# A change to a kernel

A Trainium2 kernel in Tile. Each change is traced through the code before it is run; then its result is given, and at the end why.

## The inputs

From the reference program:

~~~python
D_MODEL = 1024
BATCH = 1
SEQ = 256
DEPTH = 2
N_A = DEPTH // 2
N_B = DEPTH - N_A
N_HEADS = 8
HEAD_DIM = D_MODEL // (2 * N_HEADS)
V_DIM = 2 * HEAD_DIM
CONV_WIDTH = 3
N_GROUPS = 4
EXPERTS_PER_GROUP = 4
N_EXPERTS = N_GROUPS * EXPERTS_PER_GROUP
TOP_K = 2
D_EXPERT = D_MODEL // 2
Q_BLOCK = 128
EPS = 1e-6
NEG_INF = -1e30
kernel_name = "yoco_shortconv_diffattn_hmoe_adaln"
_drawn_inputs = setup_inputs
def setup_inputs(seed: int = 0) -> dict:
    key = jax.random.key(seed)
    ks = iter(jax.random.split(key, 40))
    D = D_MODEL
    f32 = jnp.float32
    def nrm(shape, s):
        return jax.random.normal(next(ks), shape, f32) * s
    return {
        "x": nrm((BATCH, SEQ, D), 1.0),
        "c": nrm((BATCH, D), 1.0),
        "mod_w": nrm((DEPTH, D, 6 * D), 0.5 * D ** -0.5),
        "mod_b": nrm((DEPTH, 6 * D), 0.02),
        "norm_mix_g": 1.0 + nrm((DEPTH, D), 0.02),
        "norm_ffn_g": 1.0 + nrm((DEPTH, D), 0.02),
        "conv_in_w": nrm((N_A, D, 3 * D), D ** -0.5),
        "conv_w": nrm((N_A, CONV_WIDTH, D), CONV_WIDTH ** -0.5),
        "conv_b": nrm((N_A, D), 0.02),
        "conv_out_w": nrm((N_A, D, D), D ** -0.5),
        "kv_mod_w": nrm((D, 2 * D), 0.5 * D ** -0.5),
        "kv_mod_b": nrm((2 * D,), 0.02),
        "kv_norm_g": 1.0 + nrm((D,), 0.02),
        "kv_w": nrm((D, 2 * D), D ** -0.5),
        "q_w": nrm((N_B, D, D), D ** -0.5),
        "lam_q1": nrm((N_B, HEAD_DIM), 0.1),
        "lam_k1": nrm((N_B, HEAD_DIM), 0.1),
        "lam_q2": nrm((N_B, HEAD_DIM), 0.1),
        "lam_k2": nrm((N_B, HEAD_DIM), 0.1),
        "subln_g": 1.0 + nrm((N_B, V_DIM), 0.02),
        "o_w": nrm((N_B, D, D), D ** -0.5),
        "router_group_w": nrm((DEPTH, D, N_GROUPS), D ** -0.5),
        "router_group_b": nrm((DEPTH, N_GROUPS), 0.01),
        "router_exp_w": nrm((DEPTH, D, N_EXPERTS), D ** -0.5),
        "router_exp_b": nrm((DEPTH, N_EXPERTS), 0.01),
        "exp_w1": nrm((DEPTH, N_EXPERTS, D, D_EXPERT), D ** -0.5),
        "exp_w3": nrm((DEPTH, N_EXPERTS, D, D_EXPERT), D ** -0.5),
        "exp_w2": nrm((DEPTH, N_EXPERTS, D_EXPERT, D), D_EXPERT ** -0.5),
        "final_norm_g": 1.0 + nrm((D,), 0.02),
    }
def setup_inputs(seed=0):
    import zlib
    import numpy as np
    out = dict(_drawn_inputs(seed))
    spreads = {}
    factors = {'norm_mix_g': 3.212,
     'norm_ffn_g': 3.769,
     'conv_b': 6.073,
     'kv_mod_b': 5.704,
     'kv_norm_g': 8.0,
     'lam_q1': 4.506,
     'lam_k1': 5.762,
     'lam_q2': 4.751,
     'lam_k2': 8.0,
     'subln_g': 7.807,
     'router_group_b': 6.49,
     'router_exp_b': 7.587,
     'final_norm_g': 2.743}
    for name, (base, spread) in spreads.items():
        noise = np.random.default_rng([zlib.crc32(name.encode()), seed]).standard_normal(out[name].shape)
        drawn = base * np.exp(spread * noise) if base else spread * noise
        out[name] = __import__('jax').numpy.asarray(drawn.astype(out[name].dtype))
    for name, factor in factors.items():
        out[name] = (out[name] * factor).astype(out[name].dtype)
    return out
~~~

## The kernel

This version passes the check below. Parts that the changes do not touch are left out, as marked.

~~~python
import math
from contextlib import ExitStack
import concourse.bass as bass
import concourse.tile as tile
from concourse import mybir
from concourse._compat import with_exitstack
from concourse.masks import make_identity
F32 = mybir.dt.float32
FR = mybir.dt.float32r
BF16 = mybir.dt.bfloat16
I32 = mybir.dt.int32
ALU = mybir.AluOpType
AF = mybir.ActivationFunctionType
AX = mybir.AxisListType
PSUM = bass.MemoryType.PSUM
D = 1024
S = 256
K = 8
NH = 8
NE = 16
CAP = 64
EPS = 1e-6
LAMBDA_INIT = 0.8 - 0.6 * math.exp(-0.3)
NW = 15
NT = 10
LA = 3
OV = 3, 6
@with_exitstack
def tile_yoco_trunk(ctx: ExitStack, tc: tile.TileContext,
# ... lines 30 to 34 left out
    PE, V, A, G = nc.tensor, nc.vector, nc.scalar, nc.gpsimd
    const = ctx.enter_context(tc.tile_pool(name="const", bufs=1))
    wp = ctx.enter_context(tc.tile_pool(name="wp", bufs=NW))
    bigp = ctx.enter_context(tc.tile_pool(name="bigp", bufs=4))
    rowp = ctx.enter_context(tc.tile_pool(name="rowp", bufs=2))
    p2k = ctx.enter_context(tc.tile_pool(name="p2k", bufs=NT))
    p1 = ctx.enter_context(tc.tile_pool(name="p1", bufs=1))
    sm = ctx.enter_context(tc.tile_pool(name="sm", bufs=1))
    acc = ctx.enter_context(tc.tile_pool(name="acc", bufs=7, space=PSUM))
    gvp = ctx.enter_context(tc.tile_pool(name="gvp", bufs=1, space=PSUM))
    ctx.enter_context(tc.manual_schedule())
    def ps(name):
        return acc.tile([128, 512], F32, name=name, tag="acc")
    def hi_part(hi, a):
        A.activation(hi, a, AF.Copy)
    def lo_part(eng, lo, a, hi):
        eng.tensor_tensor(lo, a, hi.bitcast(F32), op=ALU.subtract)
    def t2k(name, dt=F32, n=512):
        return p2k.tile([128, n], dt, name=name, tag="t2k")
    def pk(w):
        return w.rearrange("(p k) f -> p k f", p=128)
    def kp(w):
        return w.rearrange("(k p) f -> p k f", p=128)
    def half(h):
        return slice(512 * h, 512 * h + 512)
    stream = []
    def add(*ks, n=2):
        for i in range(n):
            for key, src in ks:
                m = src.shape[1] // n
                stream.append((key, i * m, src[:, i * m:i * m + m]))
    def vecs(key, n=8):
        src, i = vec_src[key], vec_at.setdefault(key, 0)
        for k in range(i, i + n):
            stream.append((("vec",) + key, k, pk(src)[:, k:k + 1]))
        vec_at[key] = i + n
    vec_src = {("mod", l, i): mod_w[l][:, 2048 * i:2048 * i + 2048] for l in range(2) for i in range(3)}
    vec_src["kvm", 0, 0] = kv_mod_w
    vec_at = {}
    def pair(l, n, last=False):
        es = (2 * n, 2 * n + 1)
        add(*((("w1", l, e), pk(exp_w1[l, e])) for e in es))
        add(*((("w3", l, e), pk(exp_w3[l, e])) for e in es), n=4 if last else 2)
        if last:
            for h in range(2):
                add(*((("w2", l, e, h), pk(exp_w2[l, e])[:, :, half(h)]) for e in es), n=2 + 2 * h)
        else:
            add(*((("w2", l, e), pk(exp_w2[l, e])) for e in es))
    CIN = [(blk, j) for j in range(2) for blk in "cvb"]
    GA = [("mod", 0, 1)] * 8 + [("mod", 0, 2)] * 8 + [("kvm", 0, 0)] * 8
    GAN = (1, 1), (1, 1), (1, 2), (2, 1), (1, 2), (2, 1), (1, 0), (1, 0)
    GB = [("mod", 1, 0)] * 8 + [("mod", 1, 1)] * 8 + [("mod", 1, 2)] * 8
    def halves(key, src, gs, n=(1, 1)):
        for i in range(2):
            stream.append((key, 4 * i, src[:, 4 * i:4 * i + 4]))
            for _ in range(n[i]):
                vecs(gs.pop(0), 1)
# ... lines 92 to 102 left out
    KVG = (2, 2), (2, 2), (1, 1), (1, 1)
# ... lines 104 to 110 left out
        for _ in range((4, 0)[i]):
# ... lines 112 to 114 left out
    where, size, tiles = {}, {}, {}
# ... lines 116 to 121 left out
    def upto(n):
        while nxt[0] < min(n, len(stream)):
            key, k0, src = stream[nxt[0]]
            kn, fn = src.shape[1:]
            if kn * fn < 2048:
                if part[1] == 2048:
                    part[:] = [wp.tile([128, 2048], F32, name="w"), 0]
                w = part[0][:, part[1]:part[1] + kn * fn].rearrange("p (n f) -> p n f", n=kn)
                part[1] += kn * fn
            else:
                w = wp.tile([128, kn, fn], F32, name="w")
# ... lines 133 to 138 left out
    front, last_read, spare = [0], [None], [0]
    def ahead():
        if last_read[0] is not None:
            left[last_read[0]] -= 1
            last_read[0] = None
        while front[0] < len(left) and left[front[0]] == 0:
            front[0] += 1
        upto(front[0] + NW - spare[0])
    def W(key, k):
        k0 = k - k % size[key]
        ahead()
        i = last_read[0] = where[key, k0]
        upto(i + 1)
        return tiles[key, k0][:, k - k0, :]
    prepared, order = {}, []
    def prepare(n):
        while len(prepared) < min(n, len(order)):
            kk = order[len(prepared)]
            w = W(*kk)
            hi, lo = t2k("whi", FR), t2k("wlo", FR)
            if kk[0][0] == "o" and kk[1] % 2 and kk[1] < 6:
                G.tensor_copy(hi, w)
            else:
                hi_part(hi, w)
            lo_part(V, lo, w, hi)
            prepared[kk] = hi, lo
    def parts(key, k):
        prepare(order.index((key, k)) + LA)
        return prepared[key, k]
    class Proj:
        def __init__(self, key, xh, xl, across, name):
            self.key, self.xh, self.xl, self.across = key, xh, xl, across
            self.p = [ps(name), ps(name)]
            if across:
                for p in self.p:
                    PE.matmul(p, lhsT=zero.to_broadcast([128, 128]), rhs=zero.to_broadcast([128, 512]),
                              start=True, stop=False)
        def step(self, k, tts=(0, 1)):
            wh, wl = parts(self.key, k)
            xh, xl = self.xh(k), self.xl(k)
            for i, (w, x) in enumerate(((wh, xh), (wh, xl), (wl, xh))):
                first, last = k + i == 0, k + i == K + 1
                if self.across:
                    for b in range(4):
                        PE.matmul(self.p[b // 2][:, 256 * (b % 2):256 * (b % 2) + 256],
                                  lhsT=w[:, 128 * b:128 * b + 128], rhs=x,
                                  start=False, stop=last and b % 2 == 1)
                else:
                    for tt in tts:
                        PE.matmul(self.p[tt], lhsT=x[:, 128 * tt:128 * tt + 128], rhs=w,
                                  start=first, stop=last)
    xs = const.tile([128, 2, D], F32, name="xs")
    R = const.tile([43, 512], F32, name="R")
    def to_R(r, src, pat):
        a = src.rearrange(pat, f=512)
        A.dma_start(R[r:r + a.shape[0], :], a)
    to_R(40, c, "o (r f) -> (o r) f")
    to_R(0, mod_b, "l (r f) -> (l r) f")
    for tt in range(2):
        nc.sync.dma_start(xs[:, tt], x[0, 128 * tt:128 * tt + 128, :])
    to_R(28, norm_mix_g, "l (r f) -> (l r) f")
    upto(3)
# ... lines 201 to 204 left out
    to_R(38, final_norm_g, "(r f) -> r f")
    ident = const.tile([128, 128], F32, name="ident")
    make_identity(nc, ident)
    neghalf = const.tile([128, 16], F32, name="neghalf")
    G.memset(neghalf, -0.5)
    zero = const.tile([128, 1], BF16, name="zero")
    G.memset(zero, 0.0)
    ones = const.tile([128, 128], F32, name="ones")
    G.memset(ones, 1.0)
    iot = const.tile([128, 128], F32, name="iot")
    G.iota(iot, pattern=[[1, 128]], base=0, channel_multiplier=0,
           allow_small_or_imprecise_dtypes=True)
    tri = const.tile([128, 128], F32, name="tri")
    G.iota(tri, pattern=[[-1, 128]], base=0, channel_multiplier=1,
           allow_small_or_imprecise_dtypes=True)
    G.tensor_scalar(tri, tri, 0.0, 1.0, op0=ALU.is_lt, op1=ALU.mult)
    low4 = const.tile([128, 4, 4], F32, name="low4")
    G.iota(low4, pattern=[[1, 4], [-1, 4]], base=0, channel_multiplier=0,
           allow_small_or_imprecise_dtypes=True)
    G.tensor_scalar(low4, low4, 0.0, 1.0, op0=ALU.is_gt, op1=ALU.mult)
    tmp = rowp.tile([128, D], F32, name="row")
    C33 = tmp[0:33, 0:128]
# ... lines 227 to 229 left out
    rb = const.tile([128, 2, 20], F32, name="rb")
# ... lines 231 to 244 left out
    Rc = const.tile([128, K, 21], F32, name="Rc")
    V.tensor_copy(Rc, pcol[:, 0:21 * K].rearrange("p (k v) -> p k v", k=K))
    cact = const.tile([128, K], F32, name="cact")
    A.activation(cact, Rc[:, :, 20], AF.Silu)
    class Vecs:
        def __init__(self, key, r):
            self.key, self.r, self.k, self.cols = ("vec",) + key, r, 0, {}
        def step(self):
            k = self.k
            if k == 0:
                self.p = gvp.tile([128, 512], F32, name="pg")
                for j in range(4):
                    PE.matmul(self.p[32 * j:32 * j + 32], lhsT=ident[0:42, self.r + j:self.r + j + 1].to_broadcast([42, 32]),
                              rhs=R[0:42], start=True, stop=False)
            w = W(self.key, k)
            for j in range(4):
                PE.matmul(self.p[32 * j:32 * j + 32], lhsT=cact[:, k:k + 1].to_broadcast([128, 32]),
                          rhs=w[:, half(j)], start=False, stop=k == K - 1)
            self.k += 1
            if self.k == K:
                self.rows = p1.tile([128, 512], F32, name="vrow")
                A.activation(self.rows, self.p, AF.Copy)
                for v in self.want:
                    self.column(v)
        def column(self, v):
            c = self.cols[v] = sm.tile([128, K], F32, name="pcs", bufs=4)
            for h in range(2):
                G.dma_start(c[64 * h:64 * h + 64], self.rows[32 * (2 * v + h):32 * (2 * v + h) + 1])
        def columns(self):
            p = ps("pcl")
            for k in range(K):
                for h in range(2):
                    PE.matmul(p[64 * h:64 * h + 64, 2 * k:2 * k + 2], lhsT=self.rows[:, k::8],
                              rhs=ident[:, 32 * h:32 * h + 65:64], start=True, stop=True)
            for v in range(2):
                self.cols[v] = p[:, v:2 * K:2]
        def row(self, v):
            row = rowp.tile([128, D], F32, name="row")
            for h in range(2):
                p = ps("pr")
                j = 32 * (2 * v + h)
                PE.matmul(p, lhsT=ident[:, j:j + 1].to_broadcast([128, 128]), rhs=self.rows, start=True, stop=True)
                A.activation(row[:, half(h)], p, AF.Copy)
            return row
    def mod_vecs(l, i, want):
        v = Vecs(("mod", l, i), 12 * l + 4 * i)
        v.want = want
        return v
    def shift_scale(prefix, sh, sc, gidx):
        gsc = const.tile([128, K], F32, name=prefix + "gs")
        V.scalar_tensor_tensor(gsc, sc, 1.0, Rc[:, :, gidx], op0=ALU.add, op1=ALU.mult)
        s = const.tile([128, K], F32, name=prefix + "sh")
        V.tensor_copy(s, sh)
        return s, gsc
    def row_bias(p, r, **kw):
        PE.matmul(p, lhsT=ident[0:42, r:r + 1].to_broadcast([42, 128]), rhs=R[0:42], **kw)
    class Norm:
        def __init__(self):
            self.ss = sm.tile([128, 2, 2], F32, name="ss", bufs=2)
        def square(self, tt, h):
            A.activation(t2k("sq"), xs[:, tt, half(h)], AF.Square, accum_out=self.ss[:, tt, h:h + 1])
        def rstd(self):
            ms = sm.tile([128, 2], F32, name="ms", bufs=2)
            V.tensor_add(ms, self.ss[:, :, 0], self.ss[:, :, 1])
            V.tensor_scalar(ms, ms, 1.0 / D, EPS, op0=ALU.mult, op1=ALU.add)
            rstd = sm.tile([128, 2], F32, name="rstd", bufs=2)
            G.tensor_tensor(rstd, ms, neghalf[:, 0:2], op=ALU.pow)
            return rstd
        def parts(self, xh, xl, rstd):
            for tt in range(2):
                A.activation(xh[:, tt], xs[:, tt], AF.Copy, scale=rstd[:, tt:tt + 1])
            return [lambda tt=tt, h=h: V.scalar_tensor_tensor(
                xl[:, tt, half(h)], xs[:, tt, half(h)], rstd[:, tt:tt + 1],
                xh[:, tt, half(h)].bitcast(F32), op0=ALU.mult, op1=ALU.subtract)
                for tt in range(2) for h in range(2)]
        def apply(self):
            rstd = self.rstd()
            xn = bigp.tile([128, 2, D], F32, name="xn", tag="big")
            V.tensor_scalar(xn[:, 0], xs[:, 0], rstd[:, 0:1], None, op0=ALU.mult)
            A.activation(xn[:, 1], xs[:, 1], AF.Copy, scale=rstd[:, 1:2])
            return xn
    def transposed(xn, k2):
        p = ps("ph")
        for kk in range(2):
            for tt in range(2):
                PE.transpose(p[:, 256 * kk + 128 * tt:256 * kk + 128 * tt + 128],
                             xn[:, tt, 2 * k2 + kk::8], ident)
        return p
    def pairs(p):
        return p.rearrange("p (k t) -> p k t", k=2)
    def modulate(h, mod, k, on_v, src=None):
        sh, gsc = mod
        src = h if src is None else src
        if on_v:
            V.tensor_scalar(h, src, gsc[:, k:k + 1], sh[:, k:k + 1], op0=ALU.mult, op1=ALU.add)
        else:
            A.activation(h, src, AF.Identity, scale=gsc[:, k:k + 1], bias=sh[:, k:k + 1])
    def split(xh, xl, x, eng):
        hi_part(xh, x)
        lo_part(eng, xl, x, xh)
    def router_ready(l, sh, gsc):
        p = ps("prs")
        for k in range(K):
            PE.matmul(p[:, 0:20], lhsT=sh[:, k:k + 1].to_broadcast([128, 128]), rhs=rw[:, l, k, 0:20],
                      start=k == 0, stop=k == K - 1)
        V.tensor_add(rb[:, l], rb[:, l], p[:, 0:20])
        V.tensor_tensor(rw[:, l], rw[:, l], gsc[:, :, None].to_broadcast([128, K, 32]), op=ALU.mult)
    def route(l, norm, fill):
        xT = bigp.tile([128, 2, K, 128], F32, name="xT", tag="big")
        xhl = [bigp.tile([128, 2, D], FR, name=n, tag="big") for n in ("xh", "xl")]
        pts = []
        for tt in range(2):
# ... lines 357 to 368 left out
        rstd = norm.rstd()
        lows = norm.parts(*xhl, rstd)
        lp = ps("lp")
        lq = p2k.tile([128, S], F32, name="lq", tag="t2k")
        lt = ps("lt")
        for tt in range(2):
# ... lines 375 to 380 left out
        for tt in range(2):
            PE.transpose(lt[:, 128 * tt:128 * tt + 128], lq[:, 128 * tt:128 * tt + 128], ident)
        fill()
        lg = sm.tile([128, 2, 20], F32, name="lg")
        V.tensor_reduce(lg, lt[:, 0:S].rearrange("p (t j n) -> p t n j", t=2, j=4)[:, :, 0:20],
                        axis=AX.X, op=ALU.add)
        for t in range(2):
            V.scalar_tensor_tensor(lg[:, t], lg[:, t], rstd[:, t:t + 1], rb[:, l], op0=ALU.mult, op1=ALU.add)
        r4 = lg.rearrange("p t (g e) -> p (t g) e", e=4)
        b4 = [128, 10, 4, 4]
        mine, other = r4[:, :, :, None].to_broadcast(b4), r4[:, :, None, :].to_broadcast(b4)
        ahead = p1.tile(b4, F32, name="ahead", tag="ohc", bufs=4)
        tie = p1.tile(b4, F32, name="tie", tag="ohc", bufs=4)
        V.tensor_tensor(ahead, other, mine, op=ALU.subtract)
        V.scalar_tensor_tensor(tie, ahead, 0.0, low4[:, None, :, :].to_broadcast(b4),
                               op0=ALU.is_equal, op1=ALU.mult)
        V.scalar_tensor_tensor(ahead, ahead, 0.0, tie, op0=ALU.is_gt, op1=ALU.add)
        rank = sm.tile([128, 2, 20], F32, name="rank")
        V.tensor_reduce(rank.rearrange("p t (g e) -> p (t g) e", e=4), ahead, axis=AX.X, op=ALU.add)
        ohg = sm.tile([128, 2, 4], F32, name="ohg")
        V.tensor_scalar(ohg, rank[:, :, 0:4], 1.0, None, op0=ALU.is_lt)
        sel = sm.tile([128, 3, NE], F32, name="sel")
        for t in range(2):
            V.scalar_tensor_tensor(sel[:, t].rearrange("p (g e) -> p g e", g=4),
                                   rank[:, t, 4:20].rearrange("p (g e) -> p g e", g=4), 2.0,
                                   ohg[:, t, :, None].to_broadcast([128, 4, 4]),
                                   op0=ALU.is_lt, op1=ALU.mult)
        pp = ps("pp")
        PE.matmul(pp[:, 0:32], lhsT=tri, rhs=sel[:, 0:2].rearrange("p t e -> p (t e)"),
                  start=True, stop=False)
        PE.matmul(pp[:, 16:32], lhsT=ones, rhs=sel[:, 0], start=False, stop=True)
        fill()
        lows.pop(0)()
        posm = sm.tile([128, 2, NE], F32, name="posm")
        V.scalar_tensor_tensor(posm.rearrange("p t e -> p (t e)"), pp[:, 0:32], 1.0,
                               sel[:, 0:2].rearrange("p t e -> p (t e)"), op0=ALU.add, op1=ALU.mult)
        V.tensor_scalar(posm, posm, -1.0, None, op0=ALU.add)
        G.tensor_tensor(sel[:, 2], sel[:, 0], sel[:, 1], op=ALU.add)
        def weights():
            r4 = lg.rearrange("p t (g e) -> p (t g) e", e=4)
            m5 = sm.tile([128, 10, 1], F32, name="m5")
            V.tensor_reduce(m5, r4, axis=AX.X, op=ALU.max)
            ex = sm.tile([128, 2, 20], F32, name="ex")
# ... lines 424 to 430 left out
            den = sm.tile([128, 2, 5], F32, name="den")
            V.tensor_reduce(den.rearrange("p t g -> p (t g)"), e4, axis=AX.X, op=ALU.add)
            V.reciprocal(den, den)
            V.tensor_mul(ohg, ohg, den[:, :, 1:5])
            V.tensor_mul(ohg, ohg, den[:, :, 0:1].to_broadcast([128, 2, 4]))
            comb = sm.tile([128, 2, NE], F32, name="comb")
            c4 = [128, 2, 4, 4]
            V.tensor_mul(comb.rearrange("p t (g e) -> p t g e", g=4),
                         ex[:, :, 4:20].rearrange("p t (g e) -> p t g e", g=4),
                         ohg[:, :, :, None].to_broadcast(c4))
            return comb
        return xhl, lows, posm, weights, sel[:, 2]
    def most(tot):
        pp = ps("pp")
        PE.matmul(pp[:, 0:16], lhsT=ones, rhs=tot, start=True, stop=True)
        cnt = sm.tile([128, 1], F32, name="cnt")
        V.tensor_reduce(cnt, pp[:, 0:16], axis=AX.X, op=ALU.max)
        cnti = sm.tile([128, 1], I32, name="cnti")
        V.tensor_copy(cnti, cnt)
        return cnti
    class Gather:
        def __init__(self, m, xhl, posm, comb, mod):
            self.m, self.xhl, self.comb, self.mod = m, xhl, comb, mod
            self.oh = p1.tile([128, 2, 8, CAP], FR, name="ohe")
            for tt in range(2):
                V.tensor_tensor(self.oh[:, tt], iot[:, None, 0:CAP].to_broadcast([128, 8, CAP]),
                                posm[:, tt, 8 * m:8 * m + 8][:, :, None].to_broadcast([128, 8, CAP]),
                                op=ALU.is_equal)
            self.xg = [bigp.tile([128, K, 4 * CAP], F32, name="xg", tag="big") for _ in range(2)]
        def part(self, k0, n):
            pgx = [ps("pgx") for _ in range(n)]
            for i, x in enumerate(self.xhl):
                for p, k in zip(pgx, range(k0, k0 + n)):
                    for tt in range(2):
                        PE.matmul(p, lhsT=x[:, tt, k::8], rhs=self.oh[:, tt].rearrange("p e s -> p (e s)"),
                                  start=i + tt == 0, stop=i + tt == 2)
                    if i == 1:
                        for q in range(2):
                            modulate(self.xg[q][:, k], self.mod, k, q == 0, p[:, 256 * q:256 * q + 256])
        def back(self, q):
            oh = self.oh.bitcast(F32)
            st = p2k.tile([128, 2, S], FR, name="sct", tag="t2k")
            cs = sm.tile([128, 2], F32, name="cs", bufs=2)
# ... lines 474 to 487 left out
    def moe_up(l, n, xg, nm, mid=None):
        es = (2 * n, 2 * n + 1)
        p = ps("p" + nm)
        for k in range(K):
            for i in range(2):
                c = 64 * (2 * (n % 2) + i)
                PE.matmul(p[64 * i:64 * i + 64], lhsT=xg[:, k, c:c + 64],
                          rhs=W((nm, l, es[i]), k), start=k == 0, stop=k == K - 1)
            if k == 3 and mid is not None:
                mid()
        return p
    def moe_hid(pw1, pw3):
        s = t2k("silu")
        A.activation(s, pw1, AF.Silu)
        V.tensor_mul(s, s, pw3)
        return s
    def moe_hid_T(hid):
        p = ps("pht")
        for k in range(4):
            PE.transpose(p[:, 128 * k:128 * k + 128], hid[:, k::4], ident)
        hT = p2k.tile([128, 4, 128], F32, name="hidT", tag="t2k")
        A.activation(hT, p.rearrange("p (k s) -> p k s", k=4), AF.Copy)
        return hT
    def moe_down(l, n, hT, cs, row, st):
        es = (2 * n, 2 * n + 1)
        ys = []
        py = [ps("py") for _ in range(2)]
# ... lines 515 to 531 left out
        return ys, st
    def moe_scatter(ys, st, then=None, hs=(0, 1)):
        for h in hs:
            for tt in range(2):
                p = ps("psx")
                sel = st[:, 128 * tt:128 * tt + 128]
                if len(ys[h]) == 1:
                    PE.matmul(p, lhsT=sel.bitcast(F32), rhs=ys[h][0], start=True, stop=True)
                else:
                    for i, v in enumerate(ys[h]):
                        PE.matmul(p, lhsT=sel, rhs=v, start=i == 0, stop=i == 1)
                V.tensor_add(xs[:, tt, half(h)], xs[:, tt, half(h)], p)
                if then is not None:
                    then(tt, h)
    def moe_overflow(l, xhl, posm, comb, cnti, sh, gsc, row):
        v = nc.values_load(cnti[0:1, 0:1], min_val=0, max_val=S)
        with tc.If(v > CAP):
            with tc.For_i(0, NE, 1) as ei:
                pc = sm.tile([128, 2, 1], F32, name="ovp")
                cc = sm.tile([128, 2, 1], F32, name="ovc")
                V.tensor_copy(pc, posm[:, :, bass.ds(ei, 1)])
                V.tensor_copy(cc, comb[:, :, bass.ds(ei, 1)])
                pb = sm.tile([128, 2, 1], F32, name="ovb")
                oh = p1.tile([128, 2, 128], FR, name="ovo", tag="ohc", bufs=4)
                sc = p1.tile([128, 2, 128], F32, name="ovs", tag="ohc", bufs=4)
                xw = wp.tile([128, 2 * D], F32, name="w")
                xg, wt2 = xw[:, 0:D].rearrange("p (k s) -> p k s", k=K), xw[:, D:2 * D]
                st = p2k.tile([128, S], F32, name="ovst", tag="t2k")
                wt = wp.tile([128, 2 * D], F32, name="w")
                shd = p2k.tile([128, 2, 128], F32, name="ovsl", tag="t2k")
                s, hd = shd[:, 0], shd[:, 1]
                y = t2k("ovy0"), t2k("ovy1")
                V.tensor_scalar(pb, pc, float(-CAP), None, op0=ALU.add)
                with tc.For_i(0, 2, 1):
                    for tt in range(2):
                        V.tensor_scalar(oh[:, tt], iot[:, 0:128], pb[:, tt], None, op0=ALU.is_equal)
                        V.tensor_scalar(sc[:, tt], oh[:, tt].bitcast(F32), cc[:, tt], None, op0=ALU.mult)
                    V.tensor_scalar(pb, pb, -128.0, None, op0=ALU.add)
                    for k4 in range(2):
# ... lines 571 to 618 left out
    def moe(l, norm, sh, gsc, rows, fill, then):
        fill()
        xhl, lows, posm, comb, tot = route(l, norm, fill)
        comb = [comb]
        gs = {}
        def gather(m, k0, n):
            if k0 == 0:
                gs[m] = Gather(m, xhl, posm, comb, (sh, gsc))
                while lows:
                    lows.pop(0)()
            gs[m].part(k0, n)
        def rest():
            gather(0, 4, 4)
            comb[0] = comb[0]()
        gather(0, 0, 4)
        late = None
        for n in range(8):
            last = l == 1 and n == 7
            spare[0] = 2 if OV[l] - 2 < n <= OV[l] else 3 if l == 0 and n > 5 else 0
            g, q = gs[n // 4], n // 2 % 2
            pw1 = moe_up(l, n, g.xg[q], "w1", rest if n == 0 else None)
            if n in (5, 6):
                fill()
            if last and late is not None:
                moe_scatter(*late)
            pw3 = moe_up(l, n, g.xg[q], "w3")
            hid = moe_hid(pw1, pw3)
            if late is not None and not last:
                moe_scatter(*late, hs=(0,))
            if n == 0:
                fill()
                st, cs = g.back(0)
            hT = moe_hid_T(hid)
            if late is not None and not last:
                moe_scatter(*late, hs=(1,))
            if n == 3:
                gather(1, 0, 4)
                gather(1, 4, 4)
            late = moe_down(l, n, hT, cs, rows["f"], st[:, n % 2])
            if n % 2 and n < 7:
                st, cs = gs[(n + 1) // 4].back((n + 1) // 2 % 2)
            if n == max(0, OV[l] - 2):
                cnti = most(tot)
            if l == 0 and n == 7:
                prepare(len(prepared) + 3)
            if n == OV[l]:
                ahead()
                moe_overflow(l, xhl, posm, comb[0], cnti, sh, gsc, rows["f"])
        moe_scatter(*late, then, (1,) if l == 1 else (0, 1))
    norm = Norm()
    for tt in range(2):
# ... lines 670 to 672 left out
    hT = bigp.tile([128, K, S], F32, name="hT", tag="big")
# ... lines 674 to 683 left out
    hTh, hTl = (bigp.tile([128, K, S], FR, name=n, tag="big") for n in ("hTh", "hTl"))
# ... lines 685 to 692 left out
    rw = const.tile([128, 2, K, 32], F32, name="rw")
    G.memset(rw, 0.0)
    lsum = const.tile([128, 2], F32, name="lsum")
    cw = const.tile([128, 33], F32, name="cw")
    def conv_columns():
        p = ps("pcv")
        PE.transpose(p[:, 0:33], C33, ident[0:33, 0:33])
        V.tensor_copy(cw, p[:, 0:33])
    def small_rows():
        p = ps("prb")
        PE.matmul(p[:, 0:296], lhsT=ident[0:43, 42:43].to_broadcast([43, 128]), rhs=R[:, 0:296],
                  start=True, stop=True)
        V.tensor_copy(rb, p[:, 0:40].rearrange("p (l n) -> p l n", l=2))
        V.tensor_copy(lamv, p[:, 40:296].rearrange("p (i n) -> p i n", i=4))
        V.tensor_mul(lamv[:, 0:4:2], lamv[:, 0:4:2], lamv[:, 1:4:2])
        V.tensor_reduce(lsum, lamv[:, 0:4:2], axis=AX.X, op=ALU.add)
        for l in range(2):
            G.tensor_copy(rw[:, l, :, 0:4], rg[:, l].rearrange("p (k n) -> p k n", k=K))
            G.tensor_copy(rw[:, l, :, 4:20], re[:, l].rearrange("p (k n) -> p k n", k=K))
    vb, vc = mod_vecs(0, 1, (1,)), mod_vecs(0, 2, (0,))
    vk = Vecs(("kvm", 0, 0), 24)
    vk.want = 0, 1
    gv = [vb.step] * K + [vc.step] * K + [vk.step] * 2
    taps = []
    def tick(k, n):
        for _ in range(2):
            if taps:
                taps.pop(0)()
        if k % 4 == 3:
            for _ in range(n):
                gv.pop(0)()
    yT = bigp.tile([128, K, S], F32, name="yT", tag="big")
    yTh, yTl = hTh, hTl
    def tap(z, zc, ch, d):
        if d == 0:
            V.tensor_scalar(zc, z, cw[:, 16 + ch:17 + ch], cw[:, 24 + ch:25 + ch], op0=ALU.mult, op1=ALU.add)
        else:
            t = 2 - d
            V.scalar_tensor_tensor(zc[:, d:S], z[:, 0:S - d], cw[:, 8 * t + ch:8 * t + ch + 1],
                                   zc[:, d:S], op0=ALU.mult, op1=ALU.add)
    for i, (blk, j) in enumerate(CIN):
        if blk == "c":
            czs = bigp.tile([128, 2, 4, S], F32, name="czs", tag="big")
# ... lines 736 to 759 left out
    for k in (4, 6):
        split(yTh[:, k:k + 2], yTl[:, k:k + 2], yT[:, k:k + 2], V)
    def residual(p, row, norm, tt, h):
        t = t2k("t")
        V.tensor_mul(t, p, row[:, half(h)])
        (V if h else G).tensor_tensor(xs[:, tt, half(h)], xs[:, tt, half(h)], t, op=ALU.add)
        norm.square(tt, h)
    norm = Norm()
    for h in range(2):
        pr = Proj(("cout", h), lambda k: yTh[:, k], lambda k: yTl[:, k], False, "po")
        for k in range(K):
            if h == 0 or k < 6:
                pr.step(k)
            tick(k, GAN[6 + h][k // 4])
            if (h, k) == (0, 5):
                rows = {"f": vc.row(1)}
            if (h, k) == (1, 5):
                sh, gsc = shift_scale("f0", vb.cols[1], vc.cols[0], 16)
                router_ready(0, sh, gsc)
        for tt in range(2):
            if h == 1:
                for k in (6, 7):
                    pr.step(k, (tt,))
            residual(pr.p[tt], rowa, norm, tt, h)
    kvmod = []
    fl = [vk.step, lambda: [vk.step() for _ in range(4)], vk.step, lambda: kvmod.extend(shift_scale("kv", vk.cols[0], vk.cols[1], 18))]
    def fill0():
        if fl:
            fl.pop(0)()
    normB = Norm()
    order.extend((("kv", j), k) for j in range(4) for k in range(K))
    order.extend((("q", j), k) for j in range(2) for k in range(K))
    order.extend((("o", h), k) for k in range(6) for h in range(2))
    order.extend((("o", h), k) for h in range(2) for k in range(6, 8))
    moe(0, norm, sh, gsc, rows, fill0, normB.square)
    xn = normB.apply()
    hh, hl = (bigp.tile([128, K, S], FR, name=n, tag="big") for n in ("hh", "hl"))
    qh = wp.tile([128, K, S], F32, name="w")
# ... lines 798 to 808 left out
    kT = bigp.tile([128, NH, S], F32, name="kT", tag="big")
    vv = bigp.tile([128, 2, D], F32, name="vv", tag="big")
    scratch = wp.tile([128, 2048], F32, name="w")
    prb = scratch[:, 0:1536].rearrange("p (h i n) -> p h i n", h=2, i=2)
    dist, maskb = scratch[:, 1536:1792], scratch[:, 1792:2048]
    G.iota(dist, pattern=[[-1, S]], base=128, channel_multiplier=1,
           allow_small_or_imprecise_dtypes=True)
    G.tensor_scalar(maskb, dist, 0.0, -8e30, op0=ALU.is_lt, op1=ALU.mult)
    G.tensor_scalar(dist, dist, -8.0, None, op0=ALU.mult)
    G.tensor_tensor(dist, dist, maskb, op=ALU.add)
    va, vb, vc = (mod_vecs(1, i, w) for i, w in enumerate(((0, 1), (1,), (0,))))
# ... lines 820 to 844 left out
    nlam = sm.tile([128, 1], F32, name="nlam")
    V.scalar_tensor_tensor(nlam, lsum[:, 1:2], -LAMBDA_INIT, lsum[:, 0:1], op0=ALU.add, op1=ALU.subtract)
    subc = sm.tile([128, 1], F32, name="subc")
    V.tensor_scalar(subc, cw[:, 32:33], 1.0 - LAMBDA_INIT, None, op0=ALU.mult)
    qT = wp.tile([128, NH, S], F32, name="w")
    oT, oTh, oTl = kT, hh, hl
    cols = {1: slice(0, 256), 0: slice(256, 384)}
    scs, sts, aTs, pos, ons = {}, {}, {}, {}, {}
    def q_chunk(j):
        return Proj(("q", j), lambda k: hh[:, k], lambda k: hl[:, k], True, "pq")
    def q_done(j, pr):
        for u in range(2):
            h = 4 * j + 2 * u
            A.activation(qT[:, h:h + 2], pr.p[u].rearrange("p (b t) -> p b t", b=2), AF.Copy)
    biases = {}
    def head_bias(h):
        biases[h] = p1.tile([128, S], F32, name="bias", tag="ohc", bufs=4)
        G.tensor_scalar(biases[h], dist, 2.0 ** (-8.0 * (h + 1) / NH), None, op0=ALU.mult)
    def scores(h):
        scs[h] = ps("psc0"), ps("psc1")
        for qb in (1, 0):
            for i, p in enumerate(scs[h]):
                PE.matmul(p[:, cols[qb]], lhsT=qT[64 * i:64 * i + 64, h, 128 * qb:128 * qb + 128],
                          rhs=kT[64 * i:64 * i + 64, h, 0:128 * (qb + 1)], start=True, stop=True)
    def biased(h):
        pr = prb[:, h % 2]
        st = sts[h] = sm.tile([128, 4, 4], F32, name="sms", bufs=4)
        for qb in (1, 0):
            for i, p in enumerate(scs[h]):
                V.tensor_tensor_reduce(pr[:, i, cols[qb]], p[:, cols[qb]], biases[h][:, S - 128 * (qb + 1):S],
                                       scale=0.125, scalar=-3.0e38, op0=ALU.add, op1=ALU.max,
                                       accum_out=st[:, 0, 2 * qb + i:2 * qb + i + 1])
        V.tensor_scalar(st[:, 1], st[:, 0], -1.0, None, op0=ALU.mult)
    def exps(h):
        pr, st = prb[:, h % 2], sts[h]
        for qb in (1, 0):
            for i in range(2):
                c = 2 * qb + i
                A.activation(pr[:, i, cols[qb]], pr[:, i, cols[qb]], AF.Exp, bias=st[:, 1, c:c + 1],
                             accum_out=st[:, 2, c:c + 1])
    def combine(h):
        pr, st = prb[:, h % 2], sts[h]
        V.reciprocal(st[:, 3], st[:, 2])
        V.scalar_tensor_tensor(st[:, 1, 0:2], st[:, 3, 1:4:2], nlam, st[:, 2, 0:4:2], op0=ALU.mult, op1=ALU.mult)
        for qb in (1, 0):
            V.scalar_tensor_tensor(pr[:, 0, cols[qb]], pr[:, 1, cols[qb]], st[:, 1, qb:qb + 1],
                                   pr[:, 0, cols[qb]], op0=ALU.mult, op1=ALU.add)
    def probs_T(h):
        p = ps("paT")
        for b in range(3):
            PE.transpose(p[:, 128 * b:128 * b + 128], prb[:, h % 2, 0, 128 * b:128 * b + 128], ident)
        aT = p2k.tile([128, 3, 128], F32, name="aT", tag="t2k")
        A.activation(aT, p[:, 0:384].rearrange("p (b q) -> p b q", b=3), AF.Copy)
        aTs[h] = aT
    def attend(h):
        aT = aTs[h]
        po = pos[h] = ps("poo")
        hs = slice(128 * h, 128 * h + 128)
        PE.matmul(po[:, 0:128], lhsT=aT[:, 2], rhs=vv[:, 0, hs], start=True, stop=True)
        PE.matmul(po[:, 128:256], lhsT=aT[:, 0], rhs=vv[:, 0, hs], start=True, stop=False)
        PE.matmul(po[:, 128:256], lhsT=aT[:, 1], rhs=vv[:, 1, hs], start=False, stop=True)
        o = ons[h] = p1.tile([128, 2, 128], F32, name="on", tag="ohc", bufs=4)
        for t in range(2):
            A.activation(o[:, t], po[:, 128 * t:128 * t + 128], AF.Square,
                         scale=sts[h][:, 3, 2 * t:2 * t + 1], accum_out=sts[h][:, 0, t:t + 1])
    def head_rstd(h):
        st = sts[h]
        V.tensor_scalar(st[:, 0, 0:2], st[:, 0, 0:2], 1.0 / 128, EPS, op0=ALU.mult, op1=ALU.add)
        G.tensor_tensor(st[:, 1, 2:4], st[:, 0, 0:2], neghalf[:, 0:2], op=ALU.pow)
        G.tensor_tensor(st[:, 0, 2:4], st[:, 1, 2:4], st[:, 3, 0:4:2], op=ALU.mult)
    def head_norm(h):
        for t in range(2):
            A.activation(ons[h][:, t], pos[h][:, 128 * t:128 * t + 128], AF.Copy,
                         scale=sts[h][:, 0, 2 + t:3 + t])
    def head_T(h):
        p = ps("pot")
        for t in range(2):
            PE.transpose(p[:, 128 * t:128 * t + 128], ons[h][:, t], ident)
        V.tensor_scalar(oT[:, h], p[:, 0:S], subc, None, op0=ALU.mult)
    def head_hi(h):
        hi_part(oTh[:, h], oT[:, h])
    def head_lo(h):
        lo_part(V, oTl[:, h], oT[:, h], oTh[:, h])
    def when(f, h):
        if 0 <= h < NH:
            f(h)
# ... lines 931 to 965 left out
    head_lo(NH - 1)
    sh, gsc = shift_scale("f1", vb.cols[1], vc.cols[0], 17)
    router_ready(1, sh, gsc)
    for h in range(2):
        for tt in range(2):
            for k in (6, 7):
                po2[h].step(k, (tt,))
            residual(po2[h].p[tt], rowa, norm, tt, h)
    spare[0] = 0
    rows = {}
    frow = rowp.tile([128, D], F32, name="row")
    def final_row(h):
        p = ps("pf")
        row_bias(p, 38 + h, start=True, stop=True)
        A.activation(frow[:, half(h)], p, AF.Copy)
    fl1 = [lambda: None, lambda: rows.update(f=vc.row(1)), lambda: None, lambda: None,
           lambda: final_row(0), lambda: final_row(1)]
    def fill1():
        if fl1:
            fl1.pop(0)()
    ss = sm.tile([128, 2, 2], F32, name="ss", bufs=2)
    ms = sm.tile([128, 2], F32, name="ms", bufs=2)
    def then1(tt, h):
        A.activation(t2k("sq"), xs[:, tt, half(h)], AF.Square, accum_out=ss[:, tt, h:h + 1])
        if h == 0:
            G.tensor_tensor(xs[:, tt, half(0)], xs[:, tt, half(0)], frow[:, half(0)], op=ALU.mult)
            return
        if tt == 0:
            return
        rstd = sm.tile([128, 2], F32, name="rstd", bufs=2)
        for t in range(2):
            m = ms[:, t:t + 1]
            V.tensor_add(m, ss[:, t, 0:1], ss[:, t, 1:2])
            V.tensor_scalar(m, m, 1.0 / D, EPS, op0=ALU.mult, op1=ALU.add)
            G.tensor_tensor(rstd[:, t:t + 1], m, neghalf[:, 0:1], op=ALU.pow)
        o = bigp.tile([128, 2, D], F32, name="xo", tag="big")
        for t in range(2):
            V.scalar_tensor_tensor(o[:, t, half(1)], xs[:, t, half(1)], rstd[:, t:t + 1], frow[:, half(1)],
                                   op0=ALU.mult, op1=ALU.mult)
            A.activation(o[:, t, half(0)], xs[:, t, half(0)], AF.Copy, scale=rstd[:, t:t + 1])
            for h2 in (1, 0):
                nc.sync.dma_start(out[0, 128 * t:128 * t + 128, half(h2)], o[:, t, half(h2)])
    moe(1, norm, sh, gsc, rows, fill1, then1)
_INS = ['x', 'c', 'mod_w', 'mod_b', 'norm_mix_g', 'norm_ffn_g', 'conv_in_w', 'conv_w', 'conv_b',
        'conv_out_w', 'kv_mod_w', 'kv_mod_b', 'kv_norm_g', 'kv_w', 'q_w', 'lam_q1', 'lam_k1',
        'lam_q2', 'lam_k2', 'subln_g', 'o_w', 'router_group_w', 'router_group_b',
        'router_exp_w', 'router_exp_b', 'exp_w1', 'exp_w3', 'exp_w2', 'final_norm_g']
_OUTS = [((1, 256, 1024), 'float32')]
def kernel(**inputs):
# ... lines 1015 to 1021 left out
    for name in _INS:
        a = _np.ascontiguousarray(inputs[name])
        arrays[f"in_{name}_dram"] = a
        args.append(nc.dram_tensor(f"in_{name}_dram", a.shape, _mybir.dt.from_np(a.dtype),
                                   kind="ExternalInput").ap())
    for i, (shape, dtype) in enumerate(_OUTS):
        args.append(nc.dram_tensor(f"out_{i}_dram", shape, _mybir.dt.from_np(_np.dtype(dtype)),
# ... lines 1029 to 1034 left out
~~~

## The check

Each version is built for the chip and then run in the instruction-level simulator with its race detector on. The run must end, and the outputs must be finite and agree with the reference within bounds. A version can fail by a data race, a semaphore race, a deadlock, NaN or inf, wrong values, a read of memory that it has not written, or a refusal by the build. The simulator fills memory that was never written with NaN and refuses most reads of bytes that still belong to an earlier tile. Tile gives a tile its slot at its first write; tiles of one tag take their slots in the order in which the code first writes them, while other ready work may be reordered; a deadlock over slots is found when the kernel is built. The race detector takes semaphore waits and drains, with what follows from them, as order. Queue order serves between TensorE's matmuls and transposes, except in the row-tile case below; on another engine it does not order a compute instruction's write after an earlier compute instruction's read, whatever the distance. It also counts as data races, when nothing orders them, two engines on one PSUM bank and 32-partition quadrant, reads included; two matmuls from different row tiles of one tiling mode into one bank and quadrant; and two Pool instructions in which different Q7 cores both read or both write the same 16 partitions, the cores being counted from each operand's start partition. A wait on an engine's compute instruction covers its earlier compute instructions. Most reads of SBUF or PSUM bytes last written under another tensor's name are refused, padding included.

## Change 1, to the kernel above

~~~diff
--- before.py
+++ after.py
@@ -21,9 +21,9 @@
 CAP = 64
 EPS = 1e-6
 LAMBDA_INIT = 0.8 - 0.6 * math.exp(-0.3)
-NW = 15
-NT = 10
-LA = 3
+NW = 16
+NT = 8
+LA = 2
 OV = 3, 6
 @with_exitstack
 def tile_yoco_trunk(ctx: ExitStack, tc: tile.TileContext,
@@ -36,7 +36,7 @@
     const = ctx.enter_context(tc.tile_pool(name="const", bufs=1))
     wp = ctx.enter_context(tc.tile_pool(name="wp", bufs=NW))
     bigp = ctx.enter_context(tc.tile_pool(name="bigp", bufs=4))
-    rowp = ctx.enter_context(tc.tile_pool(name="rowp", bufs=2))
+    rowp = ctx.enter_context(tc.tile_pool(name="rowp", bufs=1))
     p2k = ctx.enter_context(tc.tile_pool(name="p2k", bufs=NT))
     p1 = ctx.enter_context(tc.tile_pool(name="p1", bufs=1))
     sm = ctx.enter_context(tc.tile_pool(name="sm", bufs=1))
@@ -637,7 +637,7 @@
             spare[0] = 2 if OV[l] - 2 < n <= OV[l] else 3 if l == 0 and n > 5 else 0
             g, q = gs[n // 4], n // 2 % 2
             pw1 = moe_up(l, n, g.xg[q], "w1", rest if n == 0 else None)
-            if n in (5, 6):
+            if n == 7:
                 fill()
             if last and late is not None:
                 moe_scatter(*late)
@@ -660,7 +660,7 @@
             if n == max(0, OV[l] - 2):
                 cnti = most(tot)
             if l == 0 and n == 7:
-                prepare(len(prepared) + 3)
+                prepare(len(prepared) + 2)
             if n == OV[l]:
                 ahead()
                 moe_overflow(l, xhl, posm, comb[0], cnti, sh, gsc, rows["f"])
@@ -771,8 +771,6 @@
             if h == 0 or k < 6:
                 pr.step(k)
             tick(k, GAN[6 + h][k // 4])
-            if (h, k) == (0, 5):
-                rows = {"f": vc.row(1)}
             if (h, k) == (1, 5):
                 sh, gsc = shift_scale("f0", vb.cols[1], vc.cols[0], 16)
                 router_ready(0, sh, gsc)
@@ -781,8 +779,8 @@
                 for k in (6, 7):
                     pr.step(k, (tt,))
             residual(pr.p[tt], rowa, norm, tt, h)
-    kvmod = []
-    fl = [vk.step, lambda: [vk.step() for _ in range(4)], vk.step, lambda: kvmod.extend(shift_scale("kv", vk.cols[0], vk.cols[1], 18))]
+    kvmod, rows = [], {}
+    fl = [vk.step, lambda: rows.update(f=vc.row(1)) or [vk.step() for _ in range(4)], vk.step, lambda: kvmod.extend(shift_scale("kv", vk.cols[0], vk.cols[1], 18))]
     def fill0():
         if fl:
             fl.pop(0)()
@@ -973,22 +971,27 @@
             residual(po2[h].p[tt], rowa, norm, tt, h)
     spare[0] = 0
     rows = {}
-    frow = rowp.tile([128, D], F32, name="row")
+    frow = []
     def final_row(h):
         p = ps("pf")
         row_bias(p, 38 + h, start=True, stop=True)
-        A.activation(frow[:, half(h)], p, AF.Copy)
+        frow.append(t2k("frow"))
+        A.activation(frow[h], p, AF.Copy)
     fl1 = [lambda: None, lambda: rows.update(f=vc.row(1)), lambda: None, lambda: None,
-           lambda: final_row(0), lambda: final_row(1)]
+           lambda: [final_row(h) for h in range(2)]]
     def fill1():
         if fl1:
             fl1.pop(0)()
     ss = sm.tile([128, 2, 2], F32, name="ss", bufs=2)
     ms = sm.tile([128, 2], F32, name="ms", bufs=2)
+    xo = []
     def then1(tt, h):
-        A.activation(t2k("sq"), xs[:, tt, half(h)], AF.Square, accum_out=ss[:, tt, h:h + 1])
+        if not xo:
+            xo.append(bigp.tile([128, 2, D], F32, name="xo", tag="big"))
+        o = xo[0]
+        A.activation(o[:, tt, half(h)], xs[:, tt, half(h)], AF.Square, accum_out=ss[:, tt, h:h + 1])
         if h == 0:
-            G.tensor_tensor(xs[:, tt, half(0)], xs[:, tt, half(0)], frow[:, half(0)], op=ALU.mult)
+            G.tensor_tensor(xs[:, tt, half(0)], xs[:, tt, half(0)], frow[0], op=ALU.mult)
             return
         if tt == 0:
             return
@@ -998,9 +1001,8 @@
             V.tensor_add(m, ss[:, t, 0:1], ss[:, t, 1:2])
             V.tensor_scalar(m, m, 1.0 / D, EPS, op0=ALU.mult, op1=ALU.add)
             G.tensor_tensor(rstd[:, t:t + 1], m, neghalf[:, 0:1], op=ALU.pow)
-        o = bigp.tile([128, 2, D], F32, name="xo", tag="big")
         for t in range(2):
-            V.scalar_tensor_tensor(o[:, t, half(1)], xs[:, t, half(1)], rstd[:, t:t + 1], frow[:, half(1)],
+            V.scalar_tensor_tensor(o[:, t, half(1)], xs[:, t, half(1)], rstd[:, t:t + 1], frow[1],
                                    op0=ALU.mult, op1=ALU.mult)
             A.activation(o[:, t, half(0)], xs[:, t, half(0)], AF.Copy, scale=rstd[:, t:t + 1])
             for h2 in (1, 0):
~~~

### Trace

1. The hunks, in order.
 - Constants: `NW` 15→16 (pool `wp`, 8192 B slots), `NT` 10→8 (pool `p2k`, tag `t2k`, 2048 B slots), `LA` 3→2 (weight pairs prepared ahead).
 - `rowp` bufs 2→1 (4096 B slot, tag `row`).
 - `moe`: the fill at n 5 and 6 becomes one at n 7.
 - `moe`: `prepare(len(prepared) + 3)` becomes `+ 2`.
 - `cout` loop: `rows = {"f": vc.row(1)}` removed.
 - `fl`: `rows = {}` and `rows.update(f=vc.row(1))` in its second entry.
 - Tail: `frow` becomes two `t2k` tiles, `fl1` has five entries, the squares go into `o` (tag `big`, created in the first `then1`), and the late `xo` allocation is gone.

2. Space per partition: `wp` grows by 8192 B, `p2k` shrinks by 2 × 2048 = 4096 B, `rowp` by 4096 B. The net is 0 B. No other pool changes, so the total is exactly that of the passing build.

3. Can one `row` slot serve everything? The printed users in order are `tmp`, `rowa`, the layer 0 `f` row, layer 1's `rowa`, and the layer 1 `f` row. It is enough that each first write follows all reads of its predecessor in issue order.
 - Layer 0 `rowa` is last read in `residual(pr.p[tt], rowa, norm, tt, h)` at h=1, tt=1. The new `vc.row(1)` is issued inside `moe(0, ...)`, after that.
 - The layer 0 `f` row is last read in layer 0's `moe_down` at n=7, before the attention part where the next `rowa` is made.
 - Layer 1 `rowa` ends with the `po2` residuals. `rows.update(f=vc.row(1))` comes at fill 2 of `moe(1, ...)`.
 - `tmp` holds `C33`, read in `conv_columns`. The calls of `conv_columns` and the first `rowa` line are left out. The cumulative vector steps from `GAN` are 2, 4, 7, 10, 13, 16, so `vb` reaches 8 steps only in the fourth input projection, and `rowa` cannot precede that. The taps need `cw` from the first channel half. That order fits, though other possible `tmp` slices cannot be seen.

4. Is `vc.rows` still alive at the moved read? `vrow` has one slot. `gv` holds two `vk.step`; `fl` entry 1 makes three, entry 2 four more, seven in all, and entry 3 the eighth, which writes `vrow`. The call `vc.row(1)` stands at the head of entry 2, before its steps. `dict.update` returns None, so `or [...]` still runs the four steps. The lambda sees the same `rows` dict that `moe` was given; the later rebinding `rows = {}` happens after `moe(0)` returned.

5. Is `rows["f"]` present before its first use? Printed fill calls before the first `moe_down`: one at the top of `moe`, two in `route`, one at n=0. Entry 2 runs within `route`. `rows["f"]` is first read at the `moe_down` call. PSUM: `row` takes two `pr` banks while `lt` waits for its reduce, within seven `acc` slots. Layer 1 issues the same thing at the same place.

6. Layer 1 fills: five entries, calls at the top, `route` twice, n=0, n=7. The fifth, `[final_row(h) for h in range(2)]`, runs at n=7 after `pw1` and before `moe_down`. So `frow[0]` and `frow[1]` exist before any `then1`. In layer 0 the n=7 fill finds an empty `fl`, because four calls have drained it.

7. Does `t2k` with 8 slots hold during projections? `parts` prepares through index + LA − 1. With LA=2 that is two pairs, 4 tiles. The hard place is the final loop over `po2`: at h=0, tt=0, k=7 it prepares `("o", 1), 6`. Live are (0,6), (0,7), (1,6), that is 6 tiles, because tt=1 reads the first two again. `residual` adds `t` and `sq`: 8. With LA=3 the count was 8 + 2 = 10, the old `NT`, so the two constants move together. At the end of `cout` there are 4 pair tiles plus 2. In attention the pairs drop from 6 to 4, leaving four slots for `aT` and others as before.

8. Layer 0, n=7: `prepare` holds 4 tiles instead of 6, across the last scatter and `normB.square`. The other users kept 10 − 6 = 4 slots before and 8 − 4 = 4 now. The passing version thus bounds `st`, `ys` and `sq` together by 4 there, so `ys` takes at most 2 `t2k` tiles at that n.

9. The MoE body loses two slots without compensation from LA. At l=0, n=3 the order is `moe_down`, `back`, then `moe_overflow`. Live: old `st` (needed by `late`), new `st`, `ys` with 2 if step 8's bound holds for every n, then `ovst`, `ovsl`, `ovy0`, `ovy1`. That is 2 + 2 + 4 = 8, exactly full. At l=1, n=6: 1 + 2 + 4 = 7. Had the fills stayed at n=5 and 6, two `frow` tiles would have made 9; they now come after the overflow. Parts of `moe_down` and `moe_overflow` are left out, so four `ys` tiles at n=3 or another overflow tile cannot be excluded; either would deadlock over slots.

10. Layer 1, n=7: at the fill live are `st`, `ys` of n=6 and two `frow`: 5. `moe_scatter(*late)` then frees `ys`. Afterwards `silu` and `hidT` join `st` and `frow`: 5, then `ys`: 7 at most by the same count. `then1` no longer takes an `sq` slot.

11. The `o` tile in tag `big`, four slots. By n=7, `xh` and `xl` had their last reads in gather 1 and the overflow at n=6, and `gs[1].xg[0]` at n=5. A slot is free. The squares write all four quarters of `o` with ScalarE; the final VectorE and ScalarE writes cover the same quarters later. The cross-engine overwrite gets a semaphore from dependency tracking, and the DMAs read only after the final writes. Where the h=0 scatter with `then` is called is not printed, but it comes no earlier than n=7.

12. New operands: `G.tensor_tensor(..., frow[0])` is all SBUF, so GpSimd stays off PSUM, which the Trainium skill forbids it. `A.activation(frow[h], p)` reads PSUM, legal for ScalarE. Each `pf` is a single 512-column bank with `start=True`.

13. `NW=16`: `upto(front[0] + NW - spare[0])` counts stream items from the oldest unread and scales with the pool, so the slots set aside by `spare` for `qh`, `scratch`, `qT` and the overflow's two tiles stay the same. A smaller `LA` draws weights less far ahead, which narrows the out-of-order distance in `W`.

14. Weighing: no certain fault appears. The riskiest access is the overflow's `t2k` set at l=0, n=3, which fills all 8 slots; it closes on the `ys` bound forced by the old `prepare(len(prepared) + 3)`. The second risk is an unseen late read of `tmp` under one `row` slot. Both would be slot deadlocks at build. The forecast is a pass.

Verdict before the run: it passes the check (chance of passing: 75 in 100).

### Result

The version deadlocked.

~~~text
DeadlockException: Deadlock detected!
Tile ovst_2341 (needed by I-2320, BassTileConditionalBlock from kernel.py::548) is waiting for a slot of tag 't2k' of pool 'p2k' (bufs=8); only 6 of that tag's slots are held (by sct_1983, sct_2289, yh_2265, yh_2285, yl_2266, yl_2286), but this control-flow block can't start until as many are free as its body uses.
If the tiles on a line above must be live at the same time, raise bufs= for their tag or give some of them another tag.
  line 1032, in kernel: with _tile.TileContext(nc) as tc:
~~~

## Trying a fix

The message counts six held t2k slots at the layer 0 overflow: two sct tiles, two yh and two yl. At n == 3 moe_down leaves four tiles for the late scatter, not the two that step 9 preferred, and back adds the second sct. The body of moe_overflow takes ovst, ovsl, ovy0 and ovy1, so ten are needed: exactly the old NT, and two above NT = 8. At layer 1, n == 6, the same slip gives 1 + 4 + 4 = 9. A repair must serve both. NT = 10 would add 4096 B per partition. The four tiles hold 256 + 256 + 512 + 512 = 1536 columns, so one wp tile can hold them, if spare sets three slots aside; 16 - 3 equals the old 15 - 2.

~~~diff
--- before.py
+++ after.py
@@ -557,9 +557,10 @@
                 xw = wp.tile([128, 2 * D], F32, name="w")
                 xg, wt2 = xw[:, 0:D].rearrange("p (k s) -> p k s", k=K), xw[:, D:2 * D]
-                st = p2k.tile([128, S], F32, name="ovst", tag="t2k")
+                yw = wp.tile([128, 2 * D], F32, name="w")
+                st = yw[:, D:D + S]
                 wt = wp.tile([128, 2 * D], F32, name="w")
-                shd = p2k.tile([128, 2, 128], F32, name="ovsl", tag="t2k")
+                shd = yw[:, D + S:D + 2 * S].rearrange("p (t s) -> p t s", t=2)
                 s, hd = shd[:, 0], shd[:, 1]
-                y = t2k("ovy0"), t2k("ovy1")
+                y = yw[:, 0:512], yw[:, 512:1024]
                 V.tensor_scalar(pb, pc, float(-CAP), None, op0=ALU.add)
                 with tc.For_i(0, 2, 1):
@@ -635,5 +636,5 @@
         for n in range(8):
             last = l == 1 and n == 7
-            spare[0] = 2 if OV[l] - 2 < n <= OV[l] else 3 if l == 0 and n > 5 else 0
+            spare[0] = 3 if OV[l] - 2 < n <= OV[l] or l == 0 and n > 5 else 0
             g, q = gs[n // 4], n // 2 % 2
             pw1 = moe_up(l, n, g.xg[q], "w1", rest if n == 0 else None)
~~~

The overflow body then takes no t2k slot, so the six or five held there fit in eight. It takes three wp slots, and the stream keeps at most thirteen during those stages, as before; the weights read in two stages cover the extra slot. No space is added. Left-out lines of the body likely use st, y, s and hd only as views. An unseen row reader, or the tight t2k counts later, may still show a second deadlock. Chance of passing: 77 in 100.

The patched version passed the check.

The run confirms that the patched version builds and passes; it was not run on a chip. The patch cures the fault for the check. It keeps `NW = 16` but gives up the extra `wp` slot around the overflow; no hunk was tested alone. "At most thirteen during those stages" is false at their start: up to sixteen may be outstanding until the front moves. That left-out lines take the views was a guess.

## Why change 1 failed

This control-flow block starts only when as many `t2k` slots are free as its body uses, as the message states. The reader of `ys`, `moe_scatter(*late, hs=...)`, comes only in the following trip, after the block, so waiting cannot free those tiles. Before the change, `NT = 10` met the demand exactly.

On a chip. The build stops while the instructions are being ordered, so no program exists and nothing reaches a chip.

The trace in hindsight. Step 9 reached the right block and could not exclude four `ys` tiles, but step 14 set that aside. The printed `moe_scatter` points to four: it loops over `hs=(0, 1)`, and its general branch runs `for i, v in enumerate(ys[h])` with `stop=i == 1`, so that branch has two values per half.

Step 8's bound was unsound. It assumed that all tiles of `prepare`, `st` and `ys` are live together at n=7. There a first write may wait while the scatter's matmuls, which need none of the new tiles, free `ys`. At n=3 the block must find all its slots free before it starts.

Step 9's other counts took two `ys` tiles as well. With four, layer 1, n=6 needs 1 + 4 + 4 = 9 and not 7, and with two `frow` tiles live it would need 11 and not 9.

Step 10 also took two `ys` tiles. With four, its fill at layer 1, n=7 finds 1 + 4 + 2 = 7 tiles live, not 5. Its "7 at most" for the rest of that trip depends on how many `ys` tiles the last `moe_down` makes: the branch `len(ys[h]) == 1` may serve it, and the lines that decide are left out.

The patched version's overflow body takes no `t2k` tile in its printed lines, so neither overflow depends on that count any longer. The later first writes are ordinary work that may wait, and the pass shows that they close with 8 slots.

To carry over. When a pool's `bufs` is cut, and a control-flow block uses no more tiles of a tag than `bufs`, as with `t2k` here, add the tiles still held when the block starts to all the other tiles of that tag used inside it, since the block cannot start until that many more slots are free. Count the held tiles from the loops that consume them, not from a bound at another place where first writes may wait for ordinary work.
